# A change to a kernel

A Trainium2 kernel in raw Bass. Each change is traced through the code before it is run; then its result is given, and at the end why.

## The inputs

From the reference program:

~~~python
D_MODEL = 1024
BATCH = 1
SEQ = 1024
DEPTH = 1
CHUNK = 64
POOL_WIDTH = D_MODEL // 2
POOL_WINDOWS = (2, 4, 8, 16)
N_POOL_GROUPS = len(POOL_WINDOWS)
POOL_GROUP = POOL_WIDTH // N_POOL_GROUPS
ATTN_WIDTH = D_MODEL - POOL_WIDTH
HEAD_DIM = 64
N_HEADS = ATTN_WIDTH // HEAD_DIM
Q_BLOCK = 128
IN_WIDTH = POOL_WIDTH + 3 * ATTN_WIDTH + N_HEADS
N_EXPERTS = 32
TOP_K = 4
D_EXPERT = D_MODEL
SWIGLU_LIMIT = 7.0
SWIGLU_ALPHA = 1.702
EXPERT_BLOCK = 128
RMS_EPS = 1e-5
kernel_name = 'hybrid_pool_fox_moe_block'
_drawn_inputs = setup_inputs
def setup_inputs(seed: int = 0) -> dict:
    key = jax.random.key(seed)
    ks = jax.random.split(key, 16)
    f32 = jnp.float32
    L = DEPTH
    def nrm(k, shape, scale):
        return jax.random.normal(k, shape, f32) * scale
    return {
        'x': nrm(ks[0], (BATCH, SEQ, D_MODEL), 1.0),
        'g_mix': 1.0 + nrm(ks[1], (L, D_MODEL), 0.05),
        'w_in': nrm(ks[2], (L, D_MODEL, IN_WIDTH), D_MODEL ** -0.5),
        'b_forget': 2.0 + nrm(ks[3], (L, N_HEADS), 0.5),
        'w_pool': nrm(ks[4], (L, N_POOL_GROUPS, POOL_GROUP, POOL_GROUP), POOL_GROUP ** -0.5),
        'pool_scale': 1.0 + nrm(ks[5], (L, POOL_WIDTH), 0.1),
        'w_out': nrm(ks[6], (L, D_MODEL, D_MODEL), D_MODEL ** -0.5),
        'g_ffn': 1.0 + nrm(ks[7], (L, D_MODEL), 0.05),
        'w_router': nrm(ks[8], (L, D_MODEL, N_EXPERTS), D_MODEL ** -0.5),
        'b_router': nrm(ks[9], (L, N_EXPERTS), 0.01),
        'w_up': nrm(ks[10], (L, N_EXPERTS, D_MODEL, 2 * D_EXPERT), D_MODEL ** -0.5),
        'b_up': nrm(ks[11], (L, N_EXPERTS, 2 * D_EXPERT), 0.01),
        'w_down': nrm(ks[12], (L, N_EXPERTS, D_EXPERT, D_MODEL), D_EXPERT ** -0.5),
        'b_down': nrm(ks[13], (L, N_EXPERTS, D_MODEL), 0.01),
        'g_final': 1.0 + nrm(ks[14], (D_MODEL,), 0.05),
    }
def setup_inputs(seed=0):
    import zlib
    import numpy as np
    out = dict(_drawn_inputs(seed))
    spreads = {}
    factors = {'b_up': 8.0, 'b_down': 8.0}
    for name, (base, spread) in spreads.items():
        noise = np.random.default_rng([zlib.crc32(name.encode()), seed]).standard_normal(out[name].shape)
        drawn = base * np.exp(spread * noise) if base else spread * noise
        out[name] = __import__('jax').numpy.asarray(drawn.astype(out[name].dtype))
    for name, factor in factors.items():
        out[name] = (out[name] * factor).astype(out[name].dtype)
    return out
~~~

## The kernel

This version passes the check below. Parts that the changes do not touch are left out, as marked.

~~~python
from contextlib import ExitStack, nullcontext
import numpy as np
import concourse.bass as bass
from concourse import mybir
F32 = mybir.dt.float32
F32R = mybir.dt.float32r
BF16 = mybir.dt.bfloat16
I32 = mybir.dt.int32
U32 = mybir.dt.uint32
ALU = mybir.AluOpType
ACT = mybir.ActivationFunctionType
AX = mybir.AxisListType
P = 128
D = 1024
S = 1024
KT = D // P
NT = S // P
PW = 512
NG = 4
PAD = 16
AW = 512
HD = 64
NH = AW // HD
# ... lines 24 to 29 left out
CW = 512
# ... lines 31 to 33 left out
ITEMS = 64
# ... lines 35 to 38 left out
ROW = D + NE
class Map:
    def __init__(self, nc, at, end):
        self.nc, self.at, self.end = nc, at, end
    def take(self, name, shape, dt, at=None):
        size = 1
        for n in shape[1:]:
            size *= n
        size *= 2 if dt == BF16 else 4
        off = self.at if at is None else at
        if at is None:
            self.at += (size + 31) // 32 * 32
            assert self.at <= self.end, (name, self.at, self.end)
        return self.nc.alloc_sbuf_tensor_at(name, shape, dt, offset=off)
def build(nc, x, g_mix, w_in, b_forget, w_pool, pool_scale, w_out, g_ffn, w_router, b_router,
          w_up, b_up, w_down, b_down, g_final, ident_in, out):
    ctx = ExitStack()
    with ctx:
        def sem(name):
# ... lines 58 to 66 stand in the diff
        keep = Map(nc, (nc.sbuf_base + 31) // 32 * 32, nc.sbuf_usable_end)
        raw_at = keep.at
        raw = [keep.take(f"weights{i}", [P, KT, CW], F32) for i in range(NCH)]
        raw_r = [keep.take(f"weights{i}_r", [P, KT, CW], F32R, at=raw_at + 4 * KT * CW * i) for i in range(NCH)]
        yp_hi = keep.take("y_pool_hi", [P, 4, S], F32R, at=raw_at + 4 * KT * CW * 2)
        ya_hi = keep.take("y_attn_hi", [P, 4, S], F32R, at=raw_at + 4 * KT * CW * 3)
        h_rest = keep.take("h_t_rest", [P, KT, S], F32R, at=raw_at + 4 * KT * CW * 4)
        ident = keep.take("ident", [P, P], F32)
        identb = keep.take("identb", [P, P], BF16)
        one = keep.take("one", [P, 1], F32)
        epsb = keep.take("eps", [P, 1], F32)
        top = keep.at
# ... lines 79 to 82 left out
        psum = [ps[:, i * 512:(i + 1) * 512] for i in range(8)]
# ... lines 84 to 86 left out
        def cols(w, c0, n=CW):
            return w[:, c0:c0 + n].rearrange("(k p) n -> p k n", p=P)
        def item_chunk(e, c):
            w, c0 = (w_up, (0, D, CW, D + CW)[c]) if c < 4 else (w_down, (c - 4) * CW)
            return w[0, bass.ds(e, 1), :, c0:c0 + CW].rearrange("e (k p) n -> p (e k) n", p=P)
        w_in0 = w_in[0]
        w_out0 = w_out[0]
# ... lines 94 to 101 stand in the diff
        m = phase()
        m.end = attn_end
        h_at = m.at
        hT = m.take("h_t", [P, KT, S], F32)
        hT_r = m.take("h_t_r", [P, KT, S], F32R, at=h_at)
        x_at = m.at
        xt = [m.take(f"xt{i}", [P, D], F32) for i in range(2)]
# ... lines 109 to 119 stand in the diff
        wf_rest = m.take("w_f_rest", [P, KT, NH], F32R)
        psc = m.take("pool_scale_col", [P, NG], F32)
        bfc = m.take("b_forget_col", [NH, 1], F32)
        rc = m.take("rcount", [P, PAD], F32)
        sqj = m.take("square_dump", [P, D], BF16)
        ssq = m.take("ssq", [P, NT], F32)
        rst = m.take("rstd", [P, 2 * NT], F32)
        N_V, N_U, N_Q, GRP = 0, NT, NT + 8, NT + 24
# ... lines 128 to 142 left out
        s_wf = sem("w_f_split")
        s_wi = [sem(f"w_in_landed{i}") for i in range(4)]
        s_wo = [sem(f"w_out_landed{i}") for i in range(2)]
        W_SLOT, REST_SLOT = (0, 1, 2, 1), (None, 3, 0, 3)
# ... lines 147 to 152 stand in the diff
        s_fx = sem("neg_log_f_done")
        s_nc = sem("neg_c_stored")
        s_rc = sem("rcount_set")
        s_uv = sem("pool_dve")
        s_pm = sem("pool_product")
        s_pe = sem("pool_evacuated")
        s_ps = [sem(f"pool_stored{i}") for i in range(2)]
        s_id = sem("identity_bf16")
        POOL_DONE = []
        count = 4
        for g in range(NG):
            count += (g + 1) + 3
# ... lines 165 to 170 stand in the diff
                if c >= 2:
                    act.wait_ge(s_g, 8 * (c - 1))
                for q in range(4):
                    act.activation(quarter(raw_r[REST_SLOT[c]], q), quarter(raw[W_SLOT[c]], q), ACT.Copy).then_inc(s_va, 1)
            def w_rest(dve, c):
                rest = raw_r[REST_SLOT[c]]
                for q in range(4):
                    dve.wait_ge(s_va, 4 * (c - 1) + q + 1)
                    dve.tensor_tensor(quarter(rest, q), quarter(raw[W_SLOT[c]], q), quarter(rest, q).bitcast(F32),
                                      ALU.subtract).then_inc(s_vb, 1)
            def w_round(act, c):
                for q in range(4):
                    act.wait_ge(s_vb, 4 * (c - 1) + q + 1)
                    act.activation(quarter(raw_r[W_SLOT[c]], q), quarter(raw[W_SLOT[c]], q), ACT.Copy).then_inc(s_vc, 1)
            def h_round_copy(act, i):
                act.wait_ge(s_g, i + 1)
                tok = slice(i * P, (i + 1) * P)
                act.activation(h_rest[:, :, tok], hT[:, :, tok], ACT.Copy).then_inc(s_ha, 1)
            def h_take_rest(dve, i):
                dve.wait_ge(s_ha, i + 1)
                tok = slice(i * P, (i + 1) * P)
                dve.tensor_tensor(h_rest[:, :, tok], hT[:, :, tok], h_rest[:, :, tok].bitcast(F32),
                                  ALU.subtract).then_inc(s_hb, 1)
            def h_round(act, i):
# ... lines 195 to 208 stand in the diff
                sp.dma_start(ident[:], ident_in).then_inc(s_c, 16)
                sp.dma_start(grow[:], g_mix.to_broadcast([P, D])).then_inc(s_c, 16)
                sp.dma_start(xt[1][:], x_rows[P:2 * P, :]).then_inc(s_x[1], 16)
                sp.dma_start(raw[0][:], pro_chunks[0]).then_inc(s_wi[0], 16)
                for i in range(2, NT):
# ... lines 214 to 220 stand in the diff
                sp.dma_start(bfc[:], b_forget.rearrange("o h -> h o"), allow_slow_non_contiguous=True).then_inc(s_c2, 16)
                sp.dma_start(psc[:], pool_scale[0].rearrange("(g p) -> p g", p=P),
# ... lines 223 to 234 stand in the diff
                pool.memset(one[:], 1.0).then_inc(s_eps, 1)
# ... lines 236 to 255 stand in the diff
                eng.wait_ge(s_g, n + 1)
                if N_U <= n < N_Q:
                    g, half = divmod(n - N_U, 2)
                    if g >= 2:
# ... lines 260 to 274 stand in the diff
                def squares(i):
                    act.wait_ge(s_x[i % 2], 16 * (i // 2 + 1))
                    if i >= 1:
                        act.wait_ge(s_sq, 2 * i)
                    act.activation(sqj[:], xt[i % 2][:], ACT.Square, accum_out=ssq[:, i:i + 1]).then_inc(s_sq, 1)
                    act.wait_ge(s_sq, 2 * i + 1)
                    act.activation(rst[:, i:i + 1], ssq[:, i:i + 1], ACT.Sqrt, bias=epsb[:],
                                   scale=1.0 / D).then_inc(s_sq, 1)
                squares(0)
                for i in range(NT):
# ... lines 285 to 287 left out
                    act.activation(hT[:, 0:4, i * P:(i + 1) * P],
                                   psum[4][:].rearrange("p (k t) -> p k t", k=4), ACT.Copy).then_inc(s_he[0], 1)
                    if i % 2 == 1:
                        evac(act, i - 1)
# ... lines 292 to 302 left out
                act.activation(wf_r[:], wf[:], ACT.Copy).then_inc(s_wf, 1)
# ... lines 304 to 307 left out
                act.activation(identb[:], ident[:], ACT.Copy).then_inc(s_id, 1)
                act.wait_ge(s_fv, 3)
                act.activation(fln[:], fabs[:], ACT.Exp, scale=-1.0).then_inc(s_fa, 1)
                act.wait_ge(s_fa, 1)
                act.activation(fln[:], fln[:], ACT.Ln, bias=one[0:NH, :]).then_inc(s_fa, 1)
                def pool_out(g):
                    for half in range(2):
                        act.wait_ge(s_pm, 2 * g + half + 1)
                        if g >= 2 and half == 0:
# ... lines 317 to 333 stand in the diff
                def norm(i):
                    dve.wait_ge(s_sq, 2 * i + 2)
                    dve.reciprocal(rst[:, NT + i:NT + i + 1], rst[:, i:i + 1]).then_inc(s_rs, 1)
# ... lines 337 to 339 left out
                    dve.scalar_tensor_tensor(out=xn[i % 2][:], in0=xt[i % 2][:], scalar=rst[:, NT + i:NT + i + 1],
                                             in1=grow[:], op0=ALU.mult, op1=ALU.mult).then_inc(s_xn, 1)
                norm(0)
                for i in range(NT):
# ... lines 344 to 348 left out
                    if i % 2 == 0 and i >= 2:
                        evac(dve, i - 1)
# ... lines 351 to 356 left out
                dve.tensor_tensor(wf_rest[:], wf[:], wf_r[:].bitcast(F32), ALU.subtract).then_inc(s_wf, 1)
# ... lines 358 to 362 left out
                for half in range(2):
                    dve.wait_ge(s_f, half + 1)
                    dve.tensor_scalar(fz[:, half * 512:half * 512 + 512], psum[6 + half][0:NH, :], bfc[:], None,
                                      ALU.add).then_inc(s_fv, 1)
                dve.wait_ge(s_fv, 2)
                dve.scalar_tensor_tensor(out=fabs[:], in0=fz[:], scalar=-1.0, in1=fz[:],
                                         op0=ALU.mult, op1=ALU.max).then_inc(s_fv, 1)
                def forget_cumulate():
                    dve.wait_ge(s_fa, 2)
                    dve.scalar_tensor_tensor(out=fabs[:], in0=fz[:], scalar=0.0, in1=fln[:],
                                             op0=ALU.min, op1=ALU.subtract).then_inc(s_fv, 1)
                    dve.wait_ge(s_fv, 4)
                    dve.tensor_scalar(fln[:], fabs[:], -1.0, None, ALU.mult).then_inc(s_fx, 1)
                    dve.wait_ge(s_fx, 1)
                    dve.tensor_tensor_scan(negc[:], fln[:], fln[:], 0.0, ALU.add, ALU.max).then_inc(s_fv, 1)
                dve.wait_ge(s_rc, PAD)
                cnt = 4
                for g in range(NG):
                    evac(dve, N_U + 2 * g + 1)
                    u = ubuf[g % 2]
                    dve.wait_ge(s_ge[0], (N_U + 2 * g) // 2 + 1)
                    dve.wait_ge(s_ge[1], (N_U + 2 * g) // 2 + 1)
# ... lines 385 to 387 left out
                    for lev in range(g + 1):
                        dst = usum[lev % 2]
                        if lev >= 1:
                            dve.wait_ge(s_uv, cnt)
                        elif g >= 1:
                            dve.wait_ge(s_pm, 2 * g)
                        dve.tensor_tensor(dst[:, PAD:], src[:, PAD:], src[:, PAD - w:PAD + S - w],
                                          ALU.add).then_inc(s_uv, 1)
                        cnt += 1
                        src, w = dst, 2 * w
                    other = usum[(g + 1) % 2]
                    dve.wait_ge(s_uv, cnt)
                    dve.scalar_tensor_tensor(out=other[:, PAD:], in0=src[:, PAD:], scalar=1.0 / w,
                                             in1=u[:, PAD:], op0=ALU.mult, op1=ALU.subtract).then_inc(s_uv, 1)
                    cnt += 1
                    dve.wait_ge(s_uv, cnt)
                    dve.tensor_tensor(src[:, PAD:PAD + w - 1], src[:, PAD:PAD + w - 1], rc[:, 0:w - 1], ALU.mult).then_inc(s_uv, 1)
                    cnt += 1
                    dve.wait_ge(s_uv, cnt)
                    dve.tensor_tensor(other[:, PAD:PAD + w - 1], src[:, PAD:PAD + w - 1],
                                      u[:, PAD:PAD + w - 1], ALU.subtract).then_inc(s_uv, 1)
                    cnt += 1
# ... lines 410 to 426 stand in the diff
                    if i == 0:
                        pe.wait_ge(s_wi[0], 16)
                    pe.wait_ge(s_he[0], i + 1)
# ... lines 430 to 433 left out
                    last.then_inc(s_g, 1)
                def pool_product(g):
                    pe.wait_ge(s_uv, POOL_DONE[g])
                    if g == 0:
                        pe.wait_ge(s_fv, 2)
# ... lines 439 to 456 left out
                def split_product(o, w, w_rest, half):
                    tok = slice(half * 512, half * 512 + 512)
# ... lines 459 to 464 left out
                for half in range(2):
                    pe.wait_ge(s_hc, 4 * half + 4)
                    split_product(psum[6 + half][0:NH, :], lambda k: wf_r[:, k, :], lambda k: wf_rest[:, k, :],
                                  half).then_inc(s_f, 1)
                for n in range(N_U, GRP):
                    c, (t, half) = 1 + (n - N_U) // 8, divmod((n - N_U) % 8, 2)
# ... lines 471 to 473 left out
                    w, rest, f = raw_r[W_SLOT[c]], raw_r[REST_SLOT[c]], slice(t * P, (t + 1) * P)
                    split_product(psum[n % 4][:], lambda k: w[:, k, f], lambda k: rest[:, k, f], half).then_inc(s_g, 1)
                    if half == 1 and n >= N_U + 5 and (n - N_U - 5) // 2 < NG:
                        pool_product((n - N_U - 5) // 2)
        m = phase()
        m.end = attn_end
        ya_at = m.at
# ... lines 481 to 493 stand in the diff
        gfr = m.take("g_ffn_row", [P, D], F32)
        mix_end = m.at - 4 * (4 * S + D)
        s_mc = sem("mix_consts")
        s_oh = sem("out_proj_rounded")
        s_ol = sem("out_proj_rest_done")
        QT = 2 * NT
        ORDER = (7, 0, 6, 1, 5, 2, 4, 3)
# ... lines 501 to 507 stand in the diff
        s_rr = sem("row_sum_inv_done")
        s_Pn = [sem("prob_low_normed"), sem("prob_high_normed")]
        s_T = sem("prob_transposed")
        s_E = [sem("pt_even_done"), sem("pt_odd_done")]
        s_O = sem("attn_product")
# ... lines 513 to 522 left out
            first, tiles = 3 * (n // 2) + 2 * (n % 2), tile_of(n)[1] + 1
            return [(first + b, 4 * b, min(4, tiles - 4 * b)) for b in range(1 if n % 2 else 2)]
        def product_number(h2, g):
            return 4 * h2 + list(PRODUCT_AT.values()).index(g)
# ... lines 527 to 552 stand in the diff
                    for n in range(QT):
                        w = min(tile_of(n)[1] + 1, 4) * P
                        pool.wait_ge(s_rr, QT * j + n + 1)
                        pool.tensor_tensor(prob(n)[:, 0:w], prob(n)[:, 0:w], rrs[:, n:n + 1].to_broadcast([P, w]),
                                           ALU.mult).then_inc(s_Pn[0], 1)
            def evac_pt(eng, j, n, parity):
                h2, qi = tile_of(n)
                for tb, k0, blocks in banks(n):
# ... lines 561 to 568 stand in the diff
                    else:
                        eng.tensor_copy(dst, src).then_inc(s_E[1], 1)
            @block.scalar
            def _(act):
# ... lines 573 to 575 left out
                def exp(j, n):
                    w, c = (tile_of(n)[1] + 1) * P, n % QT
                    act.wait_ge(s_nm, QT * j + n + 1)
# ... lines 579 to 581 left out
                def y_out(j, h2, g):
                    o = product_number(h2, g)
                    act.wait_ge(s_O, NPROD * j + NPROD + o + 1)
                    r = HD * h2
                    act.activation(ya[r:r + HD, bass.ds(j, 1), g * 2 * P:(g + 1) * 2 * P],
                                   psum[7][0:HD, 0:2 * P].unsqueeze(1), ACT.Copy).then_inc(s_Oy, 1)
                exp(0, 0)
                with act.Fori(0, NH // 2) as j:
                    for n in range(QT):
# ... lines 591 to 602 left out
                    act.activation(yp_hi[:, bass.ds(j, 1), :], ypool[:, bass.ds(j, 1), :], ACT.Copy).then_inc(s_oh, 1)
                    for half in range(2):
                        act.wait_ge(s_wo[half], 16)
                        q = bass.ds(j * 2, 2)
                        act.activation(raw_r[half][:, q, :], raw[4 + half][:, q, :], ACT.Copy).then_inc(s_oh, 1)
            @block.vector
            def _(dve):
                dve.sem_inc(s_E[1], 1)
                def neg_max(j, n):
                    w, c = (tile_of(n)[1] + 1) * P, n % QT
                    dve.wait_ge(s_S, QT * j + n + 1)
                    dve.tensor_reduce(nmx[:, c:c + 1], logits_at(n)[:, 0:w], AX.X, ALU.max,
                                      negate=True).then_inc(s_nm, 1)
                def norm(j, n):
                    w, c = (tile_of(n)[1] + 1) * P, n % QT
                    dve.wait_ge(s_P, QT * j + n + 5)
                    dve.reciprocal(rrs[:, c:c + 1], rsm[:, c:c + 1]).then_inc(s_rr, 1)
                    if n % 2 == 0:
                        dve.wait_ge(s_rr, QT * j + n + 1)
                        dve.tensor_scalar(prob(n)[:, 512:w], prob(n)[:, 512:w], rrs[:, c:c + 1], None,
                                          ALU.mult).then_inc(s_Pn[1], 1)
# ... lines 624 to 626 left out
                with dve.Fori(0, NH // 2) as j:
                    for n in range(QT):
                        if n + 2 < QT:
                            norm(j, n + 1)
                            neg_max(j, n + 2)
                        elif n + 2 == QT:
                            norm(j, n + 1)
                            with dve.If(j + 1 < NH // 2):
                                neg_max(j, QT)
                        else:
                            with dve.If(j + 1 < NH // 2):
                                norm(j, QT)
                                neg_max(j, QT + 1)
                        evac_pt(dve, j, n, 1)
                    dve.wait_ge(s_oh, 3 * j + 1)
                    dve.tensor_tensor(yp_lo[:, bass.ds(j, 1), :], ypool[:, bass.ds(j, 1), :],
                                      yp_hi[:, bass.ds(j, 1), :].bitcast(F32), ALU.subtract).then_inc(s_ol, 1)
                    for half in range(2):
                        dve.wait_ge(s_oh, 3 * j + half + 2)
                        q = bass.ds(j * 2, 2)
                        dve.tensor_tensor(raw_r[4 + half][:, q, :], raw[4 + half][:, q, :], raw_r[half][:, q, :].bitcast(F32),
                                          ALU.subtract).then_inc(s_ol, 1)
            @block.tensor
# ... lines 650 to 666 stand in the diff
                        pe.wait_ge(s_E[tb % 2], TB // 2 * j + tb // 2 + 1)
                        if k0 == 0:
                            pe.wait_ge(s_Pn[0], QT * j + n + 1)
                        else:
                            pe.wait_ge(s_Pn[1], NT * j + n // 2 + 1)
                        for b in range(blocks):
                            last = pe.transpose(psum[5 + tb % 2][:, b * P:(b + 1) * P],
                                                prob(n)[:, (k0 + b) * P:(k0 + b + 1) * P], ident[:])
                        last.then_inc(s_T, 1)
                def product(j, h2, g):
                    last_step = NT * h2 + max(ORDER.index(2 * g), ORDER.index(2 * g + 1))
                    for e in range(2):
                        pe.wait_ge(s_E[e], TB // 2 * j + 1 + (banks_until(last_step) + 1 - e) // 2)
                    pe.wait_ge(s_Oy, NPROD * j + product_number(h2, g) + 1)
# ... lines 681 to 687 stand in the diff
                logits(0, 1)
                with pe.Fori(0, NH // 2) as j:
                    for n in range(QT):
                        if n + 2 < QT:
                            logits(j, n + 2)
                        else:
                            with pe.If(j + 1 < NH // 2):
                                logits(j, n + 2)
                        transposes(j, n)
                        for h2 in range(2):
                            if n - NT * h2 in PRODUCT_AT:
                                product(j, h2, PRODUCT_AT[n - NT * h2])
# ... lines 700 to 707 left out
        m2 = Map(nc, mix_end + 4 * (4 * S + D), late_at)
# ... lines 709 to 783 left out
        part = m.take("last_part", [NE, ITEMS], F32)
# ... lines 785 to 789 left out
        with nc.Block() as block:
# ... lines 791 to 803 left out
            def _(pool):
# ... lines 805 to 830 left out
                for i in range(NT):
# ... lines 832 to 834 left out
                    pool.dma_start(h2g_d[i * P:(i + 1) * P, 0:D], h2r[i % 4][:]).then_inc(s_hs[i % 4], 16)
                pool.wait_ge(s_gv, 4)
                pool.tensor_tensor(ohg[:], ohe[:], gat[:].unsqueeze(3).to_broadcast([P, NT, TOPK, NE]),
                                   ALU.mult).then_inc(s_go, 1)
                pool.wait_ge(s_gv, 5)
                pool.dma_start(h2g_d.rearrange("(i p) r -> p i r", p=P)[:, :, D:ROW], gall[:]).then_inc(s_gs, 16)
# ... lines 841 to 845 left out
            def _(act):
                def norm(i):
# ... lines 848 to 854 left out
                    act.activation(tiny[:, 4:5], tiny[:, 3:4], ACT.Sqrt, bias=epsb[:], scale=1.0 / D).then_inc(s_xs, 1)
                def h2_t(i):
                    for b in range(2):
                        act.wait_ge(s_tt, 2 * i + b + 1)
                        act.activation(h2t[:, 4 * b:4 * b + 4, :], psum[4 + b][:].rearrange("p (k t) -> p k t", k=4),
                                       ACT.Copy).then_inc(s_te, 1)
                def round_y(i):
                    tok = slice(i * P, (i + 1) * P)
                    act.activation(ya_hi[:, :, tok], ya[:, :, tok], ACT.Copy).then_inc(s_yh, 1)
# ... lines 864 to 877 left out
                act.activation(bdn_r[:], bdn[:], ACT.Copy).then_inc(s_bh, 1)
            @block.vector
            def _(dve):
# ... lines 881 to 885 left out
                def rest_y(i):
                    tok = slice(i * P, (i + 1) * P)
                    dve.wait_ge(s_yh, i + 1)
                    dve.tensor_tensor(ya_lo[:, :, tok], ya[:, :, tok], ya_hi[:, :, tok].bitcast(F32),
                                      ALU.subtract).then_inc(s_yl, 1)
# ... lines 891 to 897 left out
                def norm(i):
# ... lines 899 to 901 left out
                    dve.scalar_tensor_tensor(out=h2r[i % 4][:], in0=x2[i % 4][:], scalar=tiny[:, 5:6], in1=gfr[:],
                                             op0=ALU.mult, op1=ALU.mult).then_inc(s_h2, 1)
# ... lines 904 to 935 left out
                dve.tensor_tensor(ex[:], top8[:, :, 0:TOPK], top8[:, :, 0:1].to_broadcast([P, NT, TOPK]),
                                  ALU.subtract).then_inc(s_gl, 1)
# ... lines 938 to 955 left out
                dve.tensor_tensor(gat[:], ex[:], gsum[:, :, 1:2].to_broadcast([P, NT, TOPK]), ALU.mult).then_inc(s_gv, 2)
# ... lines 957 to 996 left out
            def _(pe):
                pe.wait_ge(s_mc, 32)
                def out_proj(i, half, between):
                    tok = slice(i * P, (i + 1) * P)
                    if i == 0:
                        pe.wait_ge(s_ol, 3 * NH // 2)
# ... lines 1003 to 1068 left out
        m.at, m.end = moe_at, late_at
        xg = m.take("xg", [P, KT, SLOTS], F32)
        rows = [m.take(f"xg_rows{b}", [P, ROW], F32) for b in range(2)]
# ... lines 1072 to 1089 left out
        BLK = (P, SLOTS - P)
# ... lines 1091 to 1118 left out
        with nc.Block() as block:
# ... lines 1120 to 1143 left out
            def _(pool):
                for b in range(2):
                    pool.memset(rows[b][:], 0.0).then_inc(s_z, 1)
# ... lines 1147 to 1174 left out
            def x_evac(eng, i, parity):
                for r in range(parity, 4, 2):
                    eng.wait_ge(s_xt, 4 * i + r + 1)
                    for b in range(2):
                        dst = xg[:, 2 * r:2 * r + 2, b * P:b * P + BLK[b]]
# ... lines 1180 to 1186 left out
            def _(act):
# ... lines 1188 to 1191 left out
                def round_copy(i, c):
                    act.wait_ge(s_raw[c], 16 * i + 16)
                    for q in range(4):
                        act.activation(quarter(wlo[c - 4], q), quarter(raw[c], q), ACT.Copy).then_inc(s_wa, 1)
                def round_chunk(i, c):
                    for q in range(4):
                        act.wait_ge(s_wb, 8 * i + 4 * (c - 4) + q + 1)
                        act.activation(quarter(raw_r[c], q), quarter(raw[c], q), ACT.Copy).then_inc(s_wc, 1)
                def round_hidden(i, part):
                    act.wait_ge(s_hf, 2 * i + part + 2)
                    act.activation(uh[:, 4 * part:4 * part + 4, :], hid[:, 4 * part:4 * part + 4, 0:P], ACT.Copy).then_inc(s_uh, 1)
                def sigmoids(i, w):
                    for part, c in enumerate(GLU):
                        act.wait_ge(s_evd, 4 * i + c + 1)
                        act.activation(sg[:, :, 0:w], gl[:, :, 0:w], ACT.Sigmoid, scale=ALPHA).then_inc(s_sg, 1)
# ... lines 1207 to 1217 left out
                def y_evac(i, w):
# ... lines 1219 to 1246 left out
                    for half in range(2):
                        for b in range(2):
# ... lines 1249 to 1252 left out
                            act.activation(yr[b][0:BLK[b], half * 512:(half + 1) * 512],
                                           psum[4 + 2 * half + b][0:BLK[b], :], ACT.Copy,
                                           scale=gc[0:BLK[b], b:b + 1]).then_inc(s_ye, 1)
# ... lines 1256 to 1264 left out
            def _(dve):
# ... lines 1266 to 1270 left out
                def position_col(i):
                    e = dve.value_load(tab[0:1, bass.ds(i, 1)], min_val=0, max_val=NE - 1)
                    dve.wait_ge(s_ip, i + 1)
                    dve.tensor_scalar(pcol[:].unsqueeze(2), posm[:, :, bass.ds(e, 1)], tbf[:, bass.ds(i, 1)], None,
                                      ALU.subtract).then_inc(s_pc, 1)
# ... lines 1276 to 1286 left out
                def x_in(i):
# ... lines 1288 to 1290 left out
                    for b in range(2):
                        dve.tensor_copy(gn[0:BLK[b], b:b + 1], rows[b][0:BLK[b], bass.ds(e + D, 1)]).then_inc(s_gn, 1)
                    x_evac(dve, i, 1)
                def weight_rest(i, c):
                    for q in range(4):
                        dve.wait_ge(s_wa, 8 * i + 4 * (c - 4) + q + 1)
                        dve.tensor_tensor(quarter(wlo[c - 4], q), quarter(raw[c], q), quarter(wlo[c - 4], q).bitcast(F32),
                                          ALU.subtract).then_inc(s_wb, 1)
                def hidden_rest(i, part):
                    dve.wait_ge(s_uh, 2 * i + part + 1)
                    h = slice(4 * part, 4 * part + 4)
                    dve.tensor_tensor(ul[:, h, :], hid[:, h, 0:P], uh[:, h, :].bitcast(F32), ALU.subtract).then_inc(s_ul, 1)
                def evac(i, w, c, e):
                    dve.wait_ge(s_pd, i * NCH + (c + 1))
                    part = c // 2
                    if c in GLU:
                        dve.wait_ge(s_hf, 2 * i + part + 1)
                        for t in range(4):
                            last = dve.tensor_scalar(gl[:, t, 0:w], psum[2 * (c % 2) + t // 2][:, (t % 2) * w:(t % 2 + 1) * w],
                                                     bup[:, 4 * part + t, bass.ds(e, 1)], LIMIT, ALU.add, ALU.min)
                        last.then_inc(s_evd, 1)
                        return
                    for t in range(4):
                        last = dve.tensor_scalar(ln_[:, t, 0:w], psum[2 * (c % 2) + t // 2][:, (t % 2) * w:(t % 2 + 1) * w],
                                                 bup[:, KT + 4 * part + t, bass.ds(e, 1)], LIMIT + 1.0, ALU.add, ALU.min)
                    last.then_inc(s_evd, 1)
                    dve.wait_ge(s_evd, 4 * i + c + 1)
                    dve.scalar_tensor_tensor(out=tm[:, :, 0:w], in0=ln_[:, :, 0:w], scalar=1.0 - LIMIT, in1=gl[:, :, 0:w],
                                             op0=ALU.max, op1=ALU.mult).then_inc(s_tm, 1)
                    dve.wait_ge(s_tm, 2 * i + part + 1)
                    dve.wait_ge(s_sg, 2 * i + part + 1)
                    dve.tensor_tensor(hid[:, 4 * part:4 * part + 4, 0:w], tm[:, :, 0:w], sg[:, :, 0:w],
                                      ALU.mult).then_inc(s_hf, 1)
# ... lines 1324 to 1327 left out
                def item(i, w):
# ... lines 1329 to 1332 left out
                    if w == P:
                        dve.tensor_copy(selx[:], pme[:, bass.ds(e, 1)].to_broadcast([P, P])).then_inc(s_bs, 1)
# ... lines 1335 to 1360 left out
            def _(pe):
# ... lines 1362 to 1395 left out
                def down(i, w, x_next):
# ... lines 1397 to 1403 left out
                    for part in range(2):
                        pe.wait_ge(s_hf, 2 * i + part + 2)
# ... lines 1406 to 1421 left out
                def split_down(i):
                    for part in range(2):
                        pe.wait_ge(s_ul, 2 * i + part + 1)
# ... lines 1425 to 1501 left out
        with nc.Block() as block:
            @block.sync
            def _(sp):
                for i in range(NT):
                    sp.dma_start(ac[i][:], acc_d[i * P:(i + 1) * P, :]).then_inc(s_fl[i], 16)
                    if i == 0:
                        sp.dma_start(gfin[:], g_final.unsqueeze(0).to_broadcast([P, D])).then_inc(s_gf, 16)
# ... lines 1509 to 1513 left out
            def _(act):
                for i in range(NT):
# ... lines 1516 to 1520 left out
                    act.activation(fs[:, NT + i:NT + i + 1], fs[:, i:i + 1], ACT.Sqrt, bias=epsb[:], scale=1.0 / D).then_inc(s_fa2, 1)
            @block.vector
            def _(dve):
                dve.wait_ge(s_gf, 16)
                for i in range(NT):
# ... lines 1526 to 1528 left out
                    dve.scalar_tensor_tensor(out=oo[i][:], in0=ac[i][:], scalar=fs[:, 2 * NT + i:2 * NT + i + 1],
                                             in1=gfin[:], op0=ALU.mult, op1=ALU.mult).then_inc(s_fo, 1)
# ... lines 1531 to 1545 left out
~~~

## The check

Each version is built for the chip and then run in the instruction-level simulator with its race detector on. The run must end, and the outputs must be finite and agree with the reference within bounds. A version can fail by a data race, a semaphore race, a deadlock, NaN or inf, wrong values, a read of memory that it has not written, or a refusal by the build. The simulator fills memory that was never written with NaN and refuses most reads of bytes that still belong to an earlier tile. The race detector takes semaphore waits and drains, with what follows from them, as order. Queue order serves between TensorE's matmuls and transposes, except in the row-tile case below; on another engine it does not order a compute instruction's write after an earlier compute instruction's read, whatever the distance. It also counts as data races, when nothing orders them, two engines on one PSUM bank and 32-partition quadrant, reads included; two matmuls from different row tiles of one tiling mode into one bank and quadrant; and two Pool instructions in which different Q7 cores both read or both write the same 16 partitions, the cores being counted from each operand's start partition. A wait on an engine's compute instruction covers its earlier compute instructions. Most reads of SBUF or PSUM bytes last written under another tensor's name are refused, padding included.

## Change 1, to the kernel above

~~~diff
--- before.py
+++ after.py
@@ -58,9 +58,9 @@
             return ctx.enter_context(nc.semaphore(name))
         x_rows = x.rearrange("b s d -> (b s) d")
         out_rows = out.rearrange("b s d -> (b s) d")
-        qk_d = nc.dram_tensor("qk_d", [2, AW, S], F32).ap()
+        qk_d = nc.dram_tensor("qk_d", [2, 2, AW, S], F32).ap()
         v_d = nc.dram_tensor("v_d", [S, AW], F32).ap()
-        negc_d = nc.dram_tensor("negc_d", [NH, S], F32).ap()
+        negc_d = nc.dram_tensor("negc_d", [NH, 2, S], F32).ap()
         yp_d = nc.dram_tensor("yp_d", [PW, S], F32).ap()
         h2g_d = nc.dram_tensor("h2g_d", [S, ROW], F32).ap()
         acc_d = nc.dram_tensor("acc_d", [S, D], F32).ap()
@@ -94,8 +94,8 @@
         pro_chunks = [cols(w_in0, PW + 2 * AW), cols(w_in0, 0), cols(w_in0, PW), cols(w_in0, PW + AW),
                       cols(w_out0, 0), cols(w_out0, CW)]
         m = Map(nc, end - 4 * 4 * S - 2 * P, end)
-        QC = [m.take(f"q_rows{i}", [P, S], F32) for i in range(2)]
-        KC = [m.take(f"k_rows{i}", [P, S], F32) for i in range(2)]
+        QS = [m.take(f"q_stack{i}", [P, S], F32R) for i in range(2)]
+        KS = [m.take(f"k_stack{i}", [P, S], F32R) for i in range(2)]
         maskb = m.take("mask", [P, P], BF16)
         s_on = sem("attn_consts")
         attn_end = end - 4 * 4 * S - 2 * P
@@ -109,11 +109,23 @@
         xn = [m.take(f"xn{i}", [P, D], F32) for i in range(2)]
         fz, fabs, fln, negc = [m.take(f"forget_{s}", [NH, S], F32, at=x_at + 4 * D * i)
                                for i, s in enumerate(("z", "abs", "ln", "neg_c"))]
+        nch = m.take("neg_c_rounded", [NH, S], F32R, at=x_at)
+        ncl = m.take("neg_c_rest", [NH, S], F32R, at=x_at + 4 * D)
+        grow_at = m.at
         grow = m.take("g_mix_row", [P, D], F32)
+        u_at = m.at
         ubuf = [m.take(f"u{i}", [P, PAD + S], F32) for i in range(2)]
         usum = [m.take(f"u_sum{i}", [P, PAD + S], F32) for i in range(2)]
+        pout_at = m.at
         pout = [m.take(f"pool_out{i}", [P, S], F32) for i in range(2)]
+        stage_at = m.at
         stage = [m.take(f"stage{i}", [P, 512], F32) for i in range(4)]
+        stage_hi = [m.take(f"stage_rounded{i}", [P, 512], F32R, at=stage_at + 4 * 512 * i) for i in range(4)]
+        stage_lo = [m.take(f"stage_rest{i}", [P, 512], F32R, at=grow_at + 4 * 512 * i if i < 2 else None) for i in range(4)]
+        QK_ROWS = HD + 2
+        QA = [m.take(f"q_and_ones{i}", [P, S], F32R, at=u_at + 4 * S * i) for i in range(2)]
+        KA = [m.take(f"k_rest_and_neg_c{i}", [P, S], F32R, at=u_at + 4 * S * (2 + i)) for i in range(2)]
+        VH = [m.take(f"v_head{i}", [P, NT, HD], F32, at=pout_at + 4 * NT * HD * i) for i in range(2)]
         wp = m.take("w_pool_sb", [P, NG, P], F32)
         wf = m.take("w_f", [P, KT, NH], F32)
         wf_r = m.take("w_f_r", [P, KT, NH], F32R)
@@ -147,6 +159,11 @@
         s_g = sem("proj_group")
         s_ge = [sem("proj_even_evacuated"), sem("proj_odd_evacuated")]
         s_st = [sem(f"proj_stored{i}") for i in range(4)]
+        s_qh = sem("qk_rounded")
+        s_ql = sem("qk_rest_done")
+        s_nh = sem("neg_c_rounded_done")
+        s_nl = sem("neg_c_rest_done")
+        s_ld = [sem(f"head_landed{i}") for i in range(2)]
         s_f = sem("forget_logits")
         s_fv = sem("forget_dve")
         s_fa = sem("forget_act")
@@ -165,6 +182,16 @@
             POOL_DONE.append(count)
         def quarter(t, q):
             return t[:, 2 * q:2 * q + 2, :]
+        def load_head(sp, h, s):
+            q = bass.ds(h * HD, HD)
+            for part in range(2):
+                sp.dma_start(QS[s][part * HD:(part + 1) * HD].bitcast(F32), qk_d[0, part, q]).then_inc(s_ld[s], 16)
+            for part in range(2):
+                sp.dma_start(KS[s][part * HD:(part + 1) * HD].bitcast(F32), qk_d[1, 0, q]).then_inc(s_ld[s], 16)
+            sp.dma_start(QA[s][0:HD].bitcast(F32), qk_d[0, 0, q]).then_inc(s_ld[s], 16)
+            sp.dma_start(KA[s][0:HD].bitcast(F32), qk_d[1, 1, q]).then_inc(s_ld[s], 16)
+            sp.dma_start(KA[s][HD:QK_ROWS].bitcast(F32), negc_d[bass.ds(h, 1)].rearrange("h a s -> (h a) s")).then_inc(s_ld[s], 16)
+            sp.dma_start(VH[s][:], v_d[:, q].rearrange("(k p) d -> p k d", p=P)).then_inc(s_ld[s], 16)
         with nc.Block() as block:
             def w_round_copy(act, c):
                 act.wait_ge(s_wi[c], 16)
@@ -195,14 +222,20 @@
                 act.wait_ge(s_hb, i + 1)
                 tok = slice(i * P, (i + 1) * P)
                 act.activation(hT_r[:, :, tok], hT[:, :, tok], ACT.Copy).then_inc(s_hc, 1)
-            def store(sp, n, slot):
-                sp.wait_ge(s_ge[n % 2], n // 2 + 1)
+            def stored_before(slot):
+                k = slot // 4
+                return 16 * min(k, 2) + 32 * max(k - 2, 0)
+            def store(sp, n):
                 if n < N_U:
-                    dst = v_d[n * P:(n + 1) * P, :]
-                else:
-                    ft, half = divmod(n - N_Q, 2)
-                    dst = qk_d[ft // 4, (ft % 4) * P:(ft % 4 + 1) * P, half * 512:half * 512 + 512]
-                sp.dma_start(dst, stage[slot % 4][:]).then_inc(s_st[slot % 4], 16)
+                    sp.wait_ge(s_ge[n % 2], n // 2 + 1)
+                    sp.dma_start(v_d[n * P:(n + 1) * P, :], stage[n % 4][:]).then_inc(s_st[n % 4], 16)
+                    return
+                ft, half = divmod(n - N_Q, 2)
+                rows, cols = slice((ft % 4) * P, (ft % 4 + 1) * P), slice(half * 512, half * 512 + 512)
+                sp.wait_ge(s_qh, n - N_Q + 1)
+                sp.dma_start(qk_d[ft // 4, 0, rows, cols], stage_hi[n % 4][:].bitcast(F32)).then_inc(s_st[n % 4], 16)
+                sp.wait_ge(s_ql, n - N_Q + 1)
+                sp.dma_start(qk_d[ft // 4, 1, rows, cols], stage_lo[n % 4][:].bitcast(F32)).then_inc(s_st[n % 4], 16)
             @block.sync
             def _(sp):
                 sp.dma_start(xt[0][:], x_rows[0:P, :]).then_inc(s_x[0], 16)
@@ -214,7 +247,7 @@
                     sp.wait_ge(s_xn, i - 1)
                     sp.dma_start(xt[i % 2][:], x_rows[i * P:(i + 1) * P, :]).then_inc(s_x[i % 2], 16)
                     if i >= 3:
-                        store(sp, i - 3, i - 3)
+                        store(sp, i - 3)
                     if i == 3:
                         sp.dma_start(raw[1][:], pro_chunks[1]).then_inc(s_wi[1], 16)
                 sp.dma_start(wf[:], cols(w_in0, PW + 3 * AW, NH)).then_inc(s_c2, 16)
@@ -223,12 +256,20 @@
                              allow_slow_non_contiguous=True).then_inc(s_c2, 16)
                 sp.dma_start(wp[:], w_pool[0].rearrange("g c d -> c g d")).then_inc(s_c2, 16)
                 for n in range(NT - 3, NT):
-                    store(sp, n, n)
+                    store(sp, n)
                 sp.dma_start(raw[2][:], pro_chunks[2]).then_inc(s_wi[2], 16)
                 sp.wait_ge(s_g, N_Q)
                 sp.dma_start(raw[1][:], pro_chunks[3]).then_inc(s_wi[3], 16)
                 for n in range(N_Q, GRP):
-                    store(sp, n, n - 8)
+                    store(sp, n)
+                    if n == N_Q + 12:
+                        for slot in range(2):
+                            sp.wait_ge(s_st[slot], stored_before(N_Q + slot + 4))
+                        sp.wait_ge(s_on, 4)
+                        sp.wait_ge(s_ps[0], 16 * NG // 2)
+                        sp.wait_ge(s_nc, 32)
+                        load_head(sp, 0, 0)
+                        load_head(sp, 1, 1)
             @block.gpsimd
             def _(pool):
                 pool.memset(epsb[:], EPS).then_inc(s_eps, 1)
@@ -236,20 +277,16 @@
                 for t in range(PAD):
                     pool.memset(rc[:, t:t + 1], 1.0 / (t + 1)).then_inc(s_rc, 1)
                 pool.wait_ge(s_rc, PAD)
-                for s in range(2):
-                    pool.memset(KC[s][HD:P], 0.0).then_inc(s_on, 1)
-                    pool.wait_ge(s_on, 3 * s + 1)
-                    pool.memset(QC[s][HD:P], 0.0).then_inc(s_on, 1)
-                    pool.wait_ge(s_on, 3 * s + 2)
-                    pool.memset(QC[s][HD:HD + 1], 1.0).then_inc(s_on, 1)
-                    pool.wait_ge(s_on, 3 * s + 3)
                 pool.memset(maskb[:], 0.0).then_inc(s_on, 1)
-                pool.wait_ge(s_on, 7)
+                pool.wait_ge(s_on, 1)
                 pool.affine_select(out=maskb[:], in_=maskb[:], pattern=[[-1, P]], compare_op=ALU.is_ge,
                                    fill=NEG, base=0, channel_multiplier=1).then_inc(s_on, 1)
                 for g in range(NG):
                     pool.wait_ge(s_pe, 2 * g + 2)
                     pool.dma_start(yp_d[g * P:(g + 1) * P, :], pout[g % 2][:]).then_inc(s_ps[g % 2], 16)
+                for s in range(2):
+                    pool.wait_ge(s_on, 2 + s)
+                    pool.memset(QA[s][HD:QK_ROWS].bitcast(F32), 1.0).then_inc(s_on, 1)
                 pool.wait_ge(s_ps[0], 16 * NG // 2)
                 pool.wait_ge(s_ps[1], 16 * NG // 2)
             def evac(eng, n):
@@ -260,15 +297,23 @@
                         eng.wait_ge(s_uv, POOL_DONE[g - 2])
                     dst = ubuf[g % 2][:, PAD + half * 512:PAD + half * 512 + 512]
                 else:
-                    slot = n if n < N_U else n - 8
-                    if slot >= 4:
-                        eng.wait_ge(s_st[slot % 4], 16 * (slot // 4))
-                    dst = stage[slot % 4][:]
-                scale = HD ** -0.5 if N_Q <= n < N_Q + 8 else 1.0
+                    if n >= 4:
+                        eng.wait_ge(s_st[n % 4], stored_before(n))
+                    dst = stage[n % 4][:]
                 if n % 2 == 0:
-                    eng.activation(dst, psum[n % 4][:], ACT.Copy, scale=scale).then_inc(s_ge[0], 1)
+                    eng.activation(dst, psum[n % 4][:], ACT.Copy).then_inc(s_ge[0], 1)
                 else:
-                    eng.tensor_scalar(dst, psum[n % 4][:], scale, None, ALU.mult).then_inc(s_ge[1], 1)
+                    eng.tensor_copy(dst, psum[n % 4][:]).then_inc(s_ge[1], 1)
+            def qk_scale(n):
+                return HD ** -0.5 if n < N_Q + 8 else 1.0
+            def qk_round(act, n):
+                act.wait_ge(s_g, n + 1)
+                act.wait_ge(s_st[n % 4], stored_before(n - 8))
+                act.activation(stage_hi[n % 4][:], psum[n % 4][:], ACT.Copy, scale=qk_scale(n)).then_inc(s_qh, 1)
+            def qk_rest(dve, n):
+                dve.wait_ge(s_qh, n - N_Q + 1)
+                dve.scalar_tensor_tensor(out=stage_lo[n % 4][:], in0=psum[n % 4][:], scalar=qk_scale(n),
+                                         in1=stage_hi[n % 4][:].bitcast(F32), op0=ALU.mult, op1=ALU.subtract).then_inc(s_ql, 1)
             @block.scalar
             def _(act):
                 act.wait_ge(s_eps, 2)
@@ -317,17 +362,25 @@
                             act.wait_ge(s_ps[g % 2], 16 * (g // 2))
                         act.activation(pout[g % 2][:, half * 512:half * 512 + 512], psum[6 + half][:], ACT.Copy,
                                        scale=psc[:, g:g + 1]).then_inc(s_pe, 1)
-                for n in range(N_U, GRP, 2):
-                    evac(act, n)
+                for n in [*range(N_U, N_Q, 2), *range(N_Q, GRP)]:
+                    if n < N_Q:
+                        evac(act, n)
+                    else:
+                        qk_round(act, n)
+                    if n == N_Q + 8:
+                        act.wait_ge(s_fv, 5)
+                        act.activation(nch[:], negc[:], ACT.Copy).then_inc(s_nh, 1)
+                    if n == N_Q + 10:
+                        act.wait_ge(s_nl, 1)
+                        act.dma_start(negc_d[:, 0, :], nch[:].bitcast(F32)).then_inc(s_nc, 16)
+                        act.dma_start(negc_d[:, 1, :], ncl[:].bitcast(F32)).then_inc(s_nc, 16)
                     if n in (N_U + 2, N_Q + 4):
                         w_round_copy(act, 2 if n < N_Q else 3)
                     if n in (N_U + 4, N_Q + 6):
                         w_round(act, 2 if n < N_Q else 3)
-                    if n >= N_U + 4 and (n - N_U - 4) // 2 < NG:
+                    if n >= N_U + 4 and n % 2 == 0 and (n - N_U - 4) // 2 < NG:
                         pool_out((n - N_U - 4) // 2)
-                act.wait_ge(s_fv, 5)
-                act.dma_start(negc_d, negc[:]).then_inc(s_nc, 16)
-                act.wait_ge(s_nc, 16)
+                act.wait_ge(s_nc, 32)
             @block.vector
             def _(dve):
                 dve.wait_ge(s_c, 32)
@@ -410,17 +463,22 @@
                     assert cnt == POOL_DONE[g]
                     if g == 1:
                         w_rest(dve, 2)
-                for n in range(N_Q + 1, GRP, 2):
-                    evac(dve, n)
+                for n in range(N_Q, GRP):
+                    qk_rest(dve, n)
                     if n == N_Q + 3:
                         forget_cumulate()
                     if n == N_Q + 5:
                         w_rest(dve, 3)
+                    if n == N_Q + 8:
+                        dve.wait_ge(s_nh, 1)
+                        dve.tensor_tensor(ncl[:], negc[:], nch[:].bitcast(F32), ALU.subtract).then_inc(s_nl, 1)
             @block.tensor
             def _(pe):
                 pe.wait_ge(s_c, 32)
                 def bank_free(n):
-                    if n >= 4:
+                    if n >= N_Q + 4:
+                        pe.wait_ge(s_ql, n - 4 - N_Q + 1)
+                    elif n >= 4:
                         pe.wait_ge(s_ge[n % 2], (n - 4) // 2 + 1)
                 def v_group(i):
                     bank_free(i)
@@ -481,13 +539,16 @@
         ya = m.take("y_attn", [P, 4, S], F32)
         ya_lo = m.take("y_attn_lo", [P, 4, S], F32R, at=ya_at)
         mix_at = m.at
-        VH = [m.take(f"v_head{i}", [P, NT, HD], F32) for i in range(2)]
         prb = [m.take(f"prob_big{i}", [P, S], F32) for i in range(2)]
         prs = [m.take(f"prob_small{i}", [P, 512], F32) for i in range(2)]
-        pt = [[m.take(f"prob_t{h}{g}", [P, 2 * g + 2, 2 * P], F32) for g in range(4)] for h in range(2)]
+        pt = [m.take(f"prob_t{g}", [P, 2 * g + 2, 2 * P], F32) for g in range(4)]
+        assert m.at <= grow_at
+        m.at = u_at + 4 * S * 4
         nmx = m.take("neg_max", [P, 16], F32)
         rsm = m.take("row_sum", [P, 16], F32)
         rrs = m.take("row_sum_inv", [P, 16], F32)
+        assert m.at <= pout_at
+        m.at = pout_at + 4 * NT * HD * 2
         yp_at = m.at
         ypool = m.take("y_pool", [P, 4, S], F32)
         yp_lo = m.take("y_pool_lo", [P, 4, S], F32R, at=yp_at)
@@ -501,7 +562,6 @@
         TB = 3 * NT
         PRODUCT_AT = {4: 3, 5: 0, 8: 2, 9: 1}
         NPROD = 8
-        s_ld = [sem(f"head_landed{i}") for i in range(2)]
         s_S = sem("logits")
         s_nm = sem("neg_max_done")
         s_P = sem("exp_done")
@@ -527,26 +587,16 @@
         with nc.Block() as block:
             @block.sync
             def _(sp):
-                def load_head(h, s):
-                    q = bass.ds(h * HD, HD)
-                    sp.dma_start(QC[s][0:HD], qk_d[0, q]).then_inc(s_ld[s], 16)
-                    sp.dma_start(KC[s][0:HD], qk_d[1, q]).then_inc(s_ld[s], 16)
-                    sp.dma_start(KC[s][HD:HD + 1], negc_d[bass.ds(h, 1), :]).then_inc(s_ld[s], 16)
-                    sp.dma_start(VH[s][:], v_d[:, q].rearrange("(k p) d -> p k d", p=P)).then_inc(s_ld[s], 16)
-                for slot in range(2):
-                    sp.wait_ge(s_st[slot], 16 * 5)
-                load_head(0, 0)
-                load_head(1, 1)
+                for slot in range(4):
+                    sp.wait_ge(s_st[slot], stored_before(GRP - 8 + slot))
                 sp.dma_start(ypool[:], yp_d.rearrange("(g p) t -> p g t", p=P)).then_inc(s_mc, 16)
                 sp.dma_start(gfr[:], g_ffn.to_broadcast([P, D])).then_inc(s_mc, 16)
-                for slot in range(4):
-                    sp.wait_ge(s_st[slot], 16 * 6)
                 for half in range(2):
                     sp.dma_start(raw[4 + half][:], pro_chunks[4 + half]).then_inc(s_wo[half], 16)
                 with sp.Fori(0, NH // 2 - 1) as j:
                     for s in range(2):
                         sp.wait_ge(s_O, NPROD * j + NPROD + 4 * (s + 1))
-                        load_head(2 * j + 2 + s, s)
+                        load_head(sp, 2 * j + 2 + s, s)
             @block.gpsimd
             def _(pool):
                 with pool.Fori(0, NH // 2) as j:
@@ -561,8 +611,8 @@
                     if tb % 2 != parity:
                         continue
                     eng.wait_ge(s_T, TB * j + 6 + tb + 1)
-                    eng.wait_ge(s_O, NPROD * j + product_number(h2, qi // 2) + 1)
-                    dst = pt[h2][qi // 2][:, k0:k0 + blocks, (qi % 2) * P:(qi % 2 + 1) * P]
+                    eng.wait_ge(s_O, NPROD * j + product_number(h2, qi // 2) + 5)
+                    dst = pt[qi // 2][:, k0:k0 + blocks, (qi % 2) * P:(qi % 2 + 1) * P]
                     src = psum[5 + parity][:, 0:blocks * P].rearrange("p (k t) -> p k t", t=P)
                     if parity == 0:
                         eng.activation(dst, src, ACT.Copy).then_inc(s_E[0], 1)
@@ -650,17 +700,19 @@
             def _(pe):
                 pe.sem_inc(s_T, 6)
                 pe.sem_inc(s_O, NPROD)
-                pe.wait_ge(s_on, 8)
+                pe.wait_ge(s_on, 4)
                 def logits(j, n):
                     h2, qi = tile_of(n)
                     if n % NT == 0:
-                        pe.wait_ge(s_ld[h2], 64 * j + 64 * (n // QT + 1))
+                        pe.wait_ge(s_ld[h2], 128 * j + 128 * (n // QT + 1))
                     pe.wait_ge(s_P, QT * j + n + (3 if n % 2 else 1))
                     w, o = (qi + 1) * P, logits_at(n)
                     for c0 in range(0, w, 512):
                         c1 = min(c0 + 512, w)
-                        pe.matmul(o[:, c0:c1], QC[h2][:, qi * P:(qi + 1) * P], KC[h2][:, c0:c1],
-                                  start=True, stop=c1 < w)
+                        keys, q = slice(c0, max(c1, c0 + 256)), slice(qi * P, (qi + 1) * P)
+                        pe.matmul(o[:, keys], QS[h2][:, q], KS[h2][:, keys], start=True, stop=False)
+                        pe.matmul(o[:, keys], QA[h2][0:QK_ROWS, q], KA[h2][0:QK_ROWS, keys],
+                                  start=False, stop=c1 < w)
                     pe.matmul(o[:, w - P:w], identb[:], maskb[:], start=False, stop=True).then_inc(s_S, 1)
                 def transposes(j, n):
                     for tb, k0, blocks in banks(n):
@@ -681,7 +733,7 @@
                     last_k = 2 * g + 1
                     for k in range(last_k + 1):
                         c = P if k == last_k else 0
-                        last = pe.matmul(psum[7][0:HD, c:2 * P], VH[h2][:, k, :], pt[h2][g][:, k, c:2 * P],
+                        last = pe.matmul(psum[7][0:HD, c:2 * P], VH[h2][:, k, :], pt[g][:, k, c:2 * P],
                                          start=(k == 0), stop=(k == last_k))
                     last.then_inc(s_O, 1)
                 logits(0, 0)
~~~

### Trace

1. Hunks in order.
- `qk_d` gains a hi/rest axis and `negc_d` becomes `[NH, 2, S]`.
- `QC`/`KC` become `QS`/`KS` in F32R, with the same bytes.
- New names: `nch` and `ncl` over `fz` and `fabs`; `stage_hi` over `stage`; `stage_lo` (two in `grow`, two new); `QA`/`KA` over `ubuf`/`usum`; `VH` over `pout`.
- New semaphores: `s_qh`, `s_ql`, `s_nh`, `s_nl`; `s_ld` moves up.
- `load_head` has eight DMAs. `store` sends two DMAs per q/k group. SP loads heads 0 and 1 after group `N_Q + 12`.
- Pool memsets are reduced, and ones are written into `QA`.
- `evac` is split, adding `qk_round` on ACT and `qk_rest` on DVE. `bank_free` uses `s_ql`.
- Phase two: one `pt` set for both heads, a new layout, new `s_ld` and `s_on` counts, and two F32R logit matmuls.

2. Does the phase-two layout fit its asserts? The first phase runs `hT` 32768, `xt` 8192, `xn` 8192, so `grow_at` is base + 49152. The second has `ya` 16384, `prb` 8192, `prs` 4096, and `pt` 2048+4096+6144+8192 = 20480. The sum is 49152, so `assert m.at <= grow_at` holds with equality. The statistics take 192 bytes at `u_at` + 16384, ending at 16576; `pout_at` is `u_at` + 4·4160 = 16640. That holds too. `ypool` starts at `pout_at` + 4096, exactly where `VH[1]` ends.

3. Does the first phase still fit? Growth is `stage_lo[2:4]`, 4096 bytes. Printed takes: 49152 + 4096 + 16640 + 8192 + 8192 + 4096 + 2048 + 768 + 32 + 32 + 64 + 2048 + 32 + 64 = 95456. Assuming `NCH` is 6, the kept part is 99136, and the end block is 16640; together 211232. The Trainium skill's SBUF page gives about 208 KiB, 212992, as usable. That leaves 1760 bytes, less the SBUF base. The lines defining `end` are left out, so this stays a small open risk. `m2` starts 64 bytes later than before, against an unseen `late_at`.

4. Stage counters. Here `N_U` = 8, `N_Q` = 16, `GRP` = 32. Each `s_st` slot gets 16 for n = 0..3, 16 for n = 4..7, then 32 for each q/k group. `qk_round(16)` waits `stored_before(8)` = 32, both v stores. `qk_round(20)` waits 64; `qk_round(28)` waits 128. The final phase-two wait is `stored_before(24 + slot)` = 160 = 32 + 4·32. Could a later store fill an earlier count? Store 28 waits `s_qh` 13, which ACT raises only after `s_st[0]` reached 128, so no.

5. `stage_lo` reuse: `qk_rest(n)` waits `s_qh`, and ACT had already waited for both stores of n−4. `grow` was last read by `norm(7)`, which precedes the transposes, the groups and hence `s_qh` through `s_xn`. Both `stage_hi` and `stage_lo` are stored under the name they were written with.

6. PSUM: ACT reads bank n%4 in `qk_round(n)`, then DVE reads it after `s_qh`. PE returns for n ≥ 20 on `s_ql` ≥ n−19, the group four earlier. For n = 16..19 the u evacuation counts apply: n = 16 waits `s_ge[0]` 7, meaning group 12. No bank has two engines at once. The DVE operation has one PSUM input, and its scale of 1/8 is exact.

7. Could the first block deadlock? `pool_out` runs at n = 12, 14, 16, 18; PE issues the matching products after 13, 15, 17, 19. Group 20 needs `s_ql` 1, which DVE reaches after the pool loop, and that loop needs `s_pm` 6 from the product after group 17. At n = 24 ACT waits `s_fv` 5, which DVE raised after group 19. DVE then waits `s_nh` after `qk_rest(24)`; ACT waits `s_nl` at 26. SP waits after store 28, past all of these. Nothing cycles.

8. `nch` over `fz`: the last `fz` read precedes `s_fv` 5. `ncl` over `fabs`: its last read raised `s_fx`, waited before the scan. Both are stored after `s_nl`, and `s_nc` 32 is waited before loading and at ACT's end.

9. Early loads. Heads 0 and 1 use rows 0..127: groups 16, 17 for Q and 24, 25 for K. SP waits 128 on slots 0 and 1, covering exactly 16, 20, 24 and 17, 21, 25. The v stores in slots 2 and 3 are ordered through `s_qh`. `QA`/`KA` lie over the pool buffers: Pool's ones follow `s_pe` 8, hence the last `pool_product` and all DVE pool reads; `s_on` runs 1, 2, 3, 4 and SP waits 4. Both `VH` buffers fit in `pout[0]`, whose two stores are awaited by `s_ps[0]` 32. `QA` rows 64 and 65 are never touched by the loads.

10. Logits: QS·KS gives (Qhi + Qlo)·Khi; QA·KA over 66 rows adds Qhi·Klo + c_hi + c_rest. Only Qlo·Klo is missing, at or below the scale of fp32 rounding. The widened `keys` reach 256 or 768, within loaded columns and inside one bank; extra columns are not read by `[:, 0:w]`. `logits_at` is left out, but its small case must already hold 512 columns for qi = 3. `start=True` comes on each bank's first matmul, and the later ones accumulate. K of 66 and 128 both begin at partition 0 and need the full row tile. The F32R data comes by DMA through an F32 bitcast with already rounded values; whether the builder demands an F32R producer is not settled by the Trainium skill.

11. `s_ld`: eight DMAs make 128 per load; logits wait 128 at j = 0, 256 for n = 16. Reload waits `s_O` 8j + 8 + 4(s+1), after that head's products and thus all its PE reads.

12. Shared `pt`: does `+ 5` match? `s_O` starts at 8, so the same g of the other head, four products before, ends at 8j + 8 + (o − 4) + 1 = 8j + o + 5. Head 1 step 8 (g3) waits for the product after step 4; step 12 (g2) for that after step 8; step 13 (g1) for that after step 9. In the next j, head 0's step 4 waits the seventh product; its issue lies in left-out lines after the loop. At j = 0, head 0 asks for at most 8, already present. No cycle appears.

13. No printed line gives a fault. The riskiest new access is the DMA into `QA`/`KA` over live pool buffers, closed by `sp.wait_ge(s_on, 4)` behind `s_pe`. What remains is tight space and the builder's treatment of bitcast F32R operands. The forecast is a pass.

Verdict before the run: it passes the check (chance of passing: 79 in 100).

### Result

The version passed the check. It also gave the right result on a Trainium2 chip.

## Why change 1 passed

A near version failed with a data race:

~~~text
RaceCondition: Serialization hazard (Pool instruction with Q7 core 4 writing SBUF partitions 64-79 then Pool instruction with Q7 core 0 writing SBUF partitions 64-79): the earlier instruction is Pool instruction #25 and engine Pool is only synchronized with Pool instructions through #23 when the current instruction issues; two Q7 cores both reading, or both writing, the same 16 SBUF partitions at the same time can corrupt data and hang the Pool engine (seen on trn2 hardware). Make the Pool engine wait for the earlier instruction's completion before it issues the current one.
Earlier instruction:
[cut]
~~~

From that version to this one (the hunks that bear on the fault; 4 others are left out):

~~~diff
--- before.py
+++ after.py
@@ -291,5 +286,6 @@
                     pool.dma_start(yp_d[g * P:(g + 1) * P, :], pout[g % 2][:]).then_inc(s_ps[g % 2], 16)
                 for s in range(2):
-                    pool.memset(QA[s][HD:QK_ROWS], 1.0).then_inc(s_on, 1)
+                    pool.wait_ge(s_on, 2 + s)
+                    pool.memset(QA[s][HD:QK_ROWS].bitcast(F32), 1.0).then_inc(s_on, 1)
                 pool.wait_ge(s_ps[0], 16 * NG // 2)
                 pool.wait_ge(s_ps[1], 16 * NG // 2)
~~~

The easiest place to break is Pool's own queue. `pool.memset(QA[s][HD:QK_ROWS].bitcast(F32), 1.0)` starts at partition 64, so core 0 writes the 64-79 group. The earlier `maskb` instructions start at partition 0, so there core 4 writes that group. The buffers differ; the conflict is two Q7 cores writing the same 16 partitions.

`pool.wait_ge(s_on, 2 + s)` keeps it right. The `maskb` memset raises `s_on` to 1 and `affine_select` to 2, so the first ones memset waits for `affine_select` to complete. The second waits for 3, the first ones memset.

The near version has no wait there. Its message names core 4 then core 0 writing partitions 64-79, with Pool synchronized only through #23 and the earlier instruction #25; the pair is likely `affine_select` and the first `QA` memset. The waits on `s_pe` in between follow ACT's work and do not cover the completion of `affine_select`. The deciding rule comes from the message; the GPSIMD page of the Trainium skill agrees that consecutive Pool instructions are no barrier between cores.

In the kernel before the change, the memsets starting at 64 came first, with `pool.wait_ge(s_on, 3 * s + 3)` before `maskb`.

The trace in hindsight. The forecast was right.

Step 9 came nearest: it counted `s_on` as 1, 2, 3, 4 and ordered the ones memsets against the pool buffers and SP's loads. It did not compare the start partitions of Pool's own instructions, nor quote `pool.wait_ge(s_on, 2 + s)`, so the place where the near version broke was left untested.

The pass settles the space doubt of step 3 and, for the builder, the bitcast F32R operands of step 10. Step 3 rested on left-out `end`, `NCH` and `late_at`; step 10 on `logits_at`; step 12 on lines after the loop.

To carry over. When a change moves or adds Pool compute instructions with different start partitions, count the Q7 cores from each operand's start and look for a Pool wait on the earlier instruction's completion, even when the buffers are disjoint.
